# A change to a kernel

A Trainium2 kernel in raw Bass. Each change is traced through the code before it is run; then its result is given, and at the end why.

## The inputs

From the reference program:

~~~python
D_MODEL = 1024
BATCH = 1
SEQ = 128
DEPTH = 2
DEC_BATCH = 1
DEC_SEQ = 512
PAST_LEN = 128
GRID_W = 64
HGRN_HEADS = 8
HGRN_DK = 128
HGRN_DV = 128
HGRN_WIDTH = HGRN_HEADS * HGRN_DK
HGRN_CHUNK = 64
ATTN_HEADS = 16
KV_HEADS = 4
HEAD_DIM = 64
ATTN_WIDTH = ATTN_HEADS * HEAD_DIM
KV_WIDTH = KV_HEADS * HEAD_DIM
Q_BLOCK = 128
ATTN_SCALE = HEAD_DIM ** -0.5
ROPE_THETA = 10000.0
PEER_HEADS = 8
PEER_KEY_DIM = 256
PEER_HALF = PEER_KEY_DIM // 2
N_KEYS = 128
N_EXPERTS = N_KEYS * N_KEYS
PEER_TOPK = 16
PEER_BLOCK = 128
DEEPNORM_ALPHA = (2 * DEPTH) ** 0.25
DEEPNORM_BETA = (8 * DEPTH) ** -0.25
EPS = 1e-6
IN_SIZES = (HGRN_WIDTH, HGRN_WIDTH, HGRN_WIDTH, HGRN_WIDTH, HGRN_WIDTH, ATTN_WIDTH, KV_WIDTH, KV_WIDTH, D_MODEL, D_MODEL)
IN_COLS = sum(IN_SIZES)
IN_OFFSETS = tuple(np.cumsum(IN_SIZES)[:-1].tolist())
kernel_name = 'hybrid_hgrn2_gqa_peer_diffusion_step'
_drawn_inputs = setup_inputs
def setup_inputs(seed: int = 0) -> dict:
    key = jax.random.key(seed)
    ks = jax.random.split(key, 26)
    def nrm(k, shape, s):
        return jax.random.normal(k, shape, jnp.float32) * s
    D = D_MODEL
    return {
        'x_prompt': nrm(ks[0], (BATCH, SEQ, D), 1.0),
        'x_sample': nrm(ks[1], (DEC_BATCH, DEC_SEQ, D), 1.0),
        'cache_attn_k': nrm(ks[2], (DEC_BATCH, DEPTH, PAST_LEN, KV_HEADS, HEAD_DIM), 1.0),
        'cache_attn_v': nrm(ks[3], (DEC_BATCH, DEPTH, PAST_LEN, KV_HEADS, HEAD_DIM), 1.0),
        'state_hgrn': nrm(ks[4], (DEC_BATCH, DEPTH, 2, HGRN_HEADS, HGRN_DK, HGRN_DV), 0.5),
        'c': nrm(ks[5], (DEC_BATCH, D), 1.0),
        'c_ctx': nrm(ks[6], (D,), 1.0),
        'w_mod': nrm(ks[7], (DEPTH, D, 6 * D), 0.5 * D ** -0.5),
        'b_mod': nrm(ks[8], (DEPTH, 6 * D), 0.02),
        'w_in': nrm(ks[9], (DEPTH, D, IN_COLS), D ** -0.5),
        'hgrn_lb_logits': nrm(ks[10], (2, DEPTH, HGRN_WIDTH), 0.1),
        'hgrn_norm_g': 1.0 + nrm(ks[11], (DEPTH, HGRN_DV), 0.02),
        'q_norm_g': 1.0 + nrm(ks[12], (DEPTH, HEAD_DIM), 0.02),
        'k_norm_g': 1.0 + nrm(ks[13], (DEPTH, HEAD_DIM), 0.02),
        'w_branch_rec': nrm(ks[14], (DEPTH, HGRN_WIDTH, D), HGRN_WIDTH ** -0.5),
        'w_branch_att': nrm(ks[15], (DEPTH, ATTN_WIDTH, D), ATTN_WIDTH ** -0.5),
        'w_out': nrm(ks[16], (DEPTH, D, D), DEEPNORM_BETA * D ** -0.5),
        'ln1_g': 1.0 + nrm(ks[17], (DEPTH, D), 0.02),
        'ln1_b': nrm(ks[18], (DEPTH, D), 0.02),
        'ln2_g': 1.0 + nrm(ks[19], (DEPTH, D), 0.02),
        'ln2_b': nrm(ks[20], (DEPTH, D), 0.02),
        'peer_w_query': nrm(ks[21], (DEPTH, D, PEER_HEADS * PEER_KEY_DIM), D ** -0.5),
        'peer_sub_keys': nrm(ks[22], (DEPTH, PEER_HEADS, 2, N_KEYS, PEER_HALF), PEER_HALF ** -0.5),
        'peer_u': nrm(ks[23], (DEPTH, N_EXPERTS, D), D ** -0.5),
        'peer_v': nrm(ks[24], (DEPTH, N_EXPERTS, D), DEEPNORM_BETA),
    }
def setup_inputs(seed=0):
    import zlib
    import numpy as np
    out = dict(_drawn_inputs(seed))
    spreads = {}
    factors = {'cache_attn_k': 8.0,
     'cache_attn_v': 8.0,
     'state_hgrn': 8.0,
     'hgrn_norm_g': 8.0,
     'q_norm_g': 8.0,
     'k_norm_g': 7.553}
    for name, (base, spread) in spreads.items():
        noise = np.random.default_rng([zlib.crc32(name.encode()), seed]).standard_normal(out[name].shape)
        drawn = base * np.exp(spread * noise) if base else spread * noise
        out[name] = __import__('jax').numpy.asarray(drawn.astype(out[name].dtype))
    for name, factor in factors.items():
        out[name] = (out[name] * factor).astype(out[name].dtype)
    return out
~~~

## The kernel

This version passes the check below. Parts that the changes do not touch are left out, as marked.

~~~python
from contextlib import ExitStack
import numpy as np
import concourse.bass as bass
from concourse import mybir
F32 = mybir.dt.float32
U32 = mybir.dt.uint32
U8 = mybir.dt.uint8
ALU = mybir.AluOpType
ACT = mybir.ActivationFunctionType
AX = mybir.AxisListType
P = 128
DEPTH = 2
D = 1024
KD = D // P
NT = 5
T = NT * P
LAT = T - P
HALF = T // 2
HEADS = 8
KV = 4
HD = 64
QH = 16
# ... lines 23 to 29 left out
CB = 512
ALPHA = float((2 * DEPTH) ** 0.25)
EPS = 1e-6
SCALE = HD ** -0.5
# ... lines 34 to 36 left out
ROWS = 8
# ... lines 38 to 46 left out
def build(nc, ins, outs):
    with ExitStack() as ctx:
        def sb(name, shape, dt=F32):
            return ctx.enter_context(nc.sbuf_tensor(name, shape, dt))
        def sem(name):
            return ctx.enter_context(nc.semaphore(name))
        x = sb("x", [P, NT, D])
        ring = sb("ring", [P, 2, KD, CB])
        ident = sb("ident", [P, P])
        cos = sb("cos", [P, NT - 1, 32])
        sin = sb("sin", [P, NT - 1, 32])
# ... lines 58 to 60 left out
        bmod = sb("bmod", [P, DEPTH, 48])
        modv = sb("modv", [P, 48, 2])
        cond = sb("cond", [P, KD, 2])
        rows_g = sb("rows_g", [P, DEPTH, P + 2 * HD])
# ... lines 65 to 67 left out
        small = sb("small", [P, 256])
        layer_base = sb("layer_base", [P, 1])
        hT = sb("hT", [P, KD, T])
        late = sb("late", [P, 8192])
        arena = sb("arena", [P, 23552])
        banks = ctx.enter_context(nc.psum_tensor("banks", [P, 8, 512], F32))
        def pair(b, n=T):
            return banks[:, b:b + 2, :].rearrange("p a n -> p (a n)")[:, 0:n]
        def halves(b):
            return banks[:, b:b + 2, 0:HALF]
        class Region:
            def __init__(self, base, at=0):
                self.base, self.at = base, at
            def take(self, n):
                self.at += n
                assert self.at <= self.base.shape[1], (self.at, self.base.shape)
# ... lines 84 to 89 stand in the diff
        hq, hv, hk0, hk1, ksum, sc = (reg.take(T) for _ in range(6))
        hk = [hk0, hk1]
        sig = [reg.take(T) for _ in range(2)]
        gl = [r3(reg.take(NT * 129), 129) for _ in range(2)]
        pre = [r3(reg.take(NT * 129), 129) for _ in range(2)]
        E = [reg.take(T) for _ in range(2)]
        X = [reg.take(T) for _ in range(2)]
        qdec = [reg.take(T) for _ in range(2)]
        reg2 = Region(late)
        kdT = [reg2.take(T) for _ in range(2)]
        S = [r3(reg2.take(4 * P), P) for _ in range(2)]
        hnew = r3(reg2.take(2 * P), P)
        o1 = reg2.take(T)
        osq = reg2.take(T)
        tot = r3(reg2.take(2 * NT), NT)
        oattT = r3(arena[:, 0:5120], T)
        reg = Region(arena, 10240)
        qkv = r3(reg.take(NT * 1536), 1536)
# ... lines 108 to 121 stand in the diff
        sgB = [reg.take(HALF) for _ in range(2)]
        y1 = reg.take(HALF)
        y2 = reg.take(HALF)
# ... lines 125 to 134 left out
        reg = Region(late, 6144)
# ... lines 136 to 150 left out
        w_free = [sem(f"w_free{s}") for s in range(2)]
        bank_free = [sem(f"bank_free{b}") for b in range(8)]
        to_act = [sem(f"to_act{b}") for b in range(8)]
# ... lines 154 to 159 stand in the diff
        v_ready, ksum_ready, tot_ready = sem("v_ready"), sem("ksum_ready"), sem("tot_ready")
        dif_ready = [sem(f"dif_ready{b}") for b in range(2)]
        exp_ready = [sem(f"exp_ready{b}") for b in range(2)]
        e_free = [sem(f"e_free{b}") for b in range(2)]
        x_ready = [sem(f"x_ready{b}") for b in range(2)]
        kdt_ready, sc_ready, state_ready = sem("kdt_ready"), sem("sc_ready"), sem("state_ready")
        hnew_ready, hnew_sent = sem("hnew_ready"), sem("hnew_sent")
# ... lines 167 to 180 stand in the diff
        var_ready, std_ready = sem("var_ready"), sem("std_ready")
# ... lines 182 to 187 left out
        row_free = [sem(f"row_free{j}") for j in range(ROWS)]
        dots_ready, gelu_ready, wv_ready = sem("dots_ready"), sem("gelu_ready"), sem("wv_ready")
        acc_zero, acc_seen, acc_done = sem("acc_zero"), sem("acc_seen"), sem("acc_done")
        acc_free = sem("acc_free")
# ... lines 192 to 208 left out
        def _(sp):
            with sp.Fori(0, DEPTH * NB // 2) as i:
                for s in range(2):
                    sp.wait_ge(w_free[s], 1)
                    sp.sem_inc(w_free[s], -1)
# ... lines 214 to 219 left out
                         ).then_inc(stored, 16)
# ... lines 221 to 228 stand in the diff
            nc.gpsimd.memset(layer_base[:], 0.0)
            pool.wait_ge(init, INIT)
            with pool.Fori(0, DEPTH) as l:
# ... lines 232 to 237 left out
                with pool.Fori(0, HEADS) as h:
                    pool.wait_ge(pre_ready, 2)
                    pool.sem_inc(pre_ready, -2)
                    for n, (d, s) in enumerate(units):
# ... lines 242 to 244 left out
                        pool.wait_ge(e_free[n % 2], 1)
                        pool.sem_inc(e_free[n % 2], -1)
# ... lines 247 to 250 left out
                    for n, (d, to_end) in enumerate([(0, 0), (0, 1), (1, 1), (1, 0)]):
                        base = pre[d][:, :, 1 - d:129 - d]
                        ref = pre[d][:, :, 128 * to_end:128 * to_end + 1].to_broadcast([P, NT, P])
                        pool.wait_ge(e_free[n % 2], 1)
                        pool.sem_inc(e_free[n % 2], -1)
                        nc.gpsimd.tensor_tensor(r3(E[n % 2], P), base, ref, ALU.subtract
                                                ).then_inc(dif_ready[n % 2], 1)
# ... lines 258 to 269 stand in the diff
                pool.wait_ge(sk_arrived, 1)
                pool.sem_inc(sk_arrived, -1)
                nc.gpsimd.tensor_copy(skT, ring[:, B_SK % 2].rearrange("p k (a n) -> p (k a) n", n=NKEYS)[:, 0:16])
                pool.drain().then_inc(sk_ready, 1)
                pool.drain().then_inc(w_free[B_SK % 2], 1)
                phase_barrier(pool, "pool")
                with pool.Fori(0, NT) as t:
                    pool.wait_ge(idx_ready, 1)
                    pool.sem_inc(idx_ready, -1)
                    for table in ("peer_u", "peer_v"):
                        with pool.Fori(0, SLOTS // ROWS) as i:
                            for r in range(0, ROWS, STAGED):
                                for j in range(r, r + STAGED):
                                    pool.wait_ge(row_free[j], 1)
                                    pool.sem_inc(row_free[j], -1)
# ... lines 285 to 298 left out
        def _(act):
# ... lines 300 to 314 left out
            def square_root(n):
                act.wait_ge(var_ready, 1)
                act.sem_inc(var_ready, -1)
                nc.scalar.activation(small[:, 0:n], small[:, 0:n], ACT.Sqrt).then_inc(std_ready, 1)
            with act.Fori(0, DEPTH) as l:
                phase_barrier(act, "act")
                for k in range(KD):
# ... lines 322 to 324 left out
                    nc.scalar.activation(hT[:, k, 0:P], banks[:, b, 0:P], ACT.Identity,
                                         bias=modv[:, SH1 * 8 + k, 0:1], scale=modv[:, SC1 * 8 + k, 0:1]
# ... lines 327 to 337 left out
                with act.Fori(0, HEADS) as h:
# ... lines 339 to 345 left out
                    for d in range(2):
# ... lines 347 to 349 left out
                        nc.scalar.activation(hk[d].rearrange("p (a n) -> p a n", a=2), halves(b), ACT.Sigmoid,
                                             scale=-1.0).then_inc(kneg_ready, 1)
# ... lines 352 to 357 left out
                    for d in range(2):
                        c = bass.ds((l * 2 + d) * HEADS + h, 1)
                        nc.scalar.activation(gl[d][:, :, 1:129], r3(sig[d], P), ACT.Ln,
                                             bias=lbf[:, c], scale=omlb[:, c]).then_inc(log_ready, 1)
# ... lines 362 to 383 left out
                    for d in range(2):
                        act.dma_start(outs[4][bass.ds((l * 2 + d) * HEADS + h, 1)].rearrange("a p n -> p (a n)"),
                                      hnew[:, d, :]).then_inc(hnew_sent, 16)
                    act.wait_ge(to_act[4], 1)
                    act.sem_inc(to_act[4], -1)
                    nc.scalar.activation(osq, pair(4), ACT.Square).then_inc(osq_ready, 1)
# ... lines 390 to 395 left out
                act.dma_start(kpast, ins["cache_k"][bass.ds(l, 1)].rearrange("a p n -> p (a n)")).then_inc(past_full, 16)
                act.dma_start(vpast, ins["cache_v"][bass.ds(l, 1)].rearrange("a p n -> p (a n)")).then_inc(past_full, 16)
                for g in range(3 * NT):
                    b = g % 8
                    c = (1024, 0, 512)[g // NT]
# ... lines 401 to 410 stand in the diff
                for kp in range(2):
                    act.wait_ge(to_act[2 * kp], 1)
# ... lines 413 to 457 stand in the diff
                with act.Fori(0, KD):
                    for f in range(2):
                        act.wait_ge(sg_free[f], 1)
                        act.sem_inc(sg_free[f], -1)
# ... lines 462 to 501 left out
                def peer_act(t, more):
# ... lines 503 to 512 left out
                    for first, count, mine in ((0, TURNS_A, ALL_ROWS), (TURNS_A, TURNS - TURNS_A, PE_ROWS)):
                        with act.Fori(0, count) as i:
                            for n, j in enumerate(mine):
                                act.wait_ge(diag_used, 1)
                                act.sem_inc(diag_used, -1)
                                nc.scalar.activation(diag[n % DIAGS], ident[:], ACT.Copy,
                                                     scale=wv[:, bass.ds((i + first) * ROWS + j, 1)]
# ... lines 520 to 531 left out
        def _(pe):
# ... lines 533 to 547 left out
            def at(b, t):
                return banks[:, b + t // 4, t % 4 * P:(t % 4 + 1) * P]
# ... lines 550 to 558 left out
            with pe.Fori(0, DEPTH) as l:
                with pe.Fori(0, B_GATE // 2):
                    for s in range(2):
                        pe.wait_ge(w_full[s], 16)
# ... lines 563 to 574 stand in the diff
                    pe.wait_ge(bank_free[4 + b], 1)
                    pe.sem_inc(bank_free[4 + b], -1)
                    nc.tensor.transpose(banks[:, 4 + b, 0:P], x[:, 0, k * P:(k + 1) * P], ident[:]
# ... lines 578 to 582 left out
                    last.then_inc(to_dve[b], 1)
# ... lines 584 to 665 left out
                for g in range(3 * NT):
# ... lines 667 to 671 left out
                    if g % NT == NT - 1:
# ... lines 673 to 680 stand in the diff
                    for t in range(NT + 1):
                        src = qkv[:, t, 1024 + kp * P:1024 + (kp + 1) * P] if t < NT else kpast[:, kp * P:(kp + 1) * P]
                        last = nc.tensor.transpose(at(2 * kp, t), src, ident[:])
# ... lines 684 to 746 stand in the diff
                        s = (B_MIX + n) % 2
                        pe.wait_ge(w_full[s], 16)
                        pe.sem_inc(w_full[s], -16)
                        for f in range(2):
                            for c, rhs in enumerate([hT, hT, orecT, oattT]):
# ... lines 752 to 758 left out
                                last.then_inc((to_act if c < 2 else to_dve)[b], 1)
                        pe.drain().then_inc(w_free[s], 1)
# ... lines 761 to 817 left out
                with pe.Fori(0, NT) as t:
# ... lines 819 to 843 left out
                    pe.drain().then_inc(acc_free, 1)
# ... lines 845 to 847 left out
        def _(dve):
# ... lines 849 to 851 left out
            m = r3(small[:, 0:16], 8)
            V.tensor_tensor(m, z[0], z[1], ALU.max)
# ... lines 854 to 859 stand in the diff
            V.tensor_copy(masks[:].rearrange("p n i -> p (n i)"), arena[:, 0:(2 * NL + 1) * P])
# ... lines 861 to 868 left out
            V.tensor_scalar(lbf[:, 16:32], lbf[:, 16:32], LOG_FLOOR, None, ALU.add).then_inc(lb_ready, 1)
            dve.drain()
            def inverse_root(n):
                dve.drain().then_inc(var_ready, 1)
                dve.wait_ge(std_ready, 1)
                dve.sem_inc(std_ready, -1)
                V.reciprocal(small[:, 0:n], small[:, 0:n])
                dve.drain()
# ... lines 877 to 913 left out
            with dve.Fori(0, DEPTH) as l:
                with dve.Fori(0, B_GATE // 2) as i:
# ... lines 916 to 925 stand in the diff
                                    1.0, None, ALU.add)
                phase_barrier(dve, "dve")
                for k in range(KD):
                    b = k % 4
                    dve.wait_ge(to_dve[b], 1)
                    dve.sem_inc(to_dve[b], -1)
                    V.tensor_scalar(hT[:, k, P:T], banks[:, b, :], modv[:, SC1 * 8 + k, 1:2],
                                    modv[:, SH1 * 8 + k, 1:2], ALU.mult, ALU.add).then_inc(bank_free[b], 1)
                phase_barrier(dve, "dve")
                phase_barrier(dve, "dve")
                with dve.Fori(0, HEADS) as h:
# ... lines 937 to 1001 left out
                    V.tensor_tensor(r3(o1, P), r3(pair(4), P), small[:, 0:NT].unsqueeze(2).to_broadcast([P, NT, P]),
                                    ALU.mult).then_inc(bank_free[4], 1)
                    dve.drain()
                    V.tensor_tensor(r3(o1, P), r3(o1, P), rows_g[:, bass.ds(l, 1), 0:P].to_broadcast([P, NT, P]),
                                    ALU.mult)
                    dve.drain()
# ... lines 1008 to 1067 stand in the diff
                        dve.wait_ge(sg_ready[f], 1)
                        dve.sem_inc(sg_ready[f], -1)
                        dve.wait_ge(to_dve[4 * f + 2], 1)
                        dve.sem_inc(to_dve[4 * f + 2], -1)
                        V.tensor_tensor(y1, banks[:, 4 * f + 2, 0:HALF], sgA[f], ALU.mult
                                        ).then_inc(bank_free[4 * f + 2], 1)
                        dve.wait_ge(to_dve[4 * f + 3], 1)
                        dve.sem_inc(to_dve[4 * f + 3], -1)
                        V.tensor_tensor(y2, banks[:, 4 * f + 3, 0:HALF], sgB[f], ALU.mult
                                        ).then_inc(bank_free[4 * f + 3], 1)
                        dve.drain().then_inc(sg_free[f], 1)
# ... lines 1079 to 1145 left out
                def peer_dve(t, more):
                    ht = h2[:, bass.ds(t, 1), :].rearrange("p a n -> p (a n)")
                    with dve.Fori(0, TURNS) as i:
                        for j in range(ROWS):
                            dve.wait_ge(row_full[j], (((l * NT + t) * 2) * TURNS + i + 1) * 16)
                            V.scalar_tensor_tensor(grow[j], grow[j], 1.0, ht, ALU.mult, ALU.mult,
                                                   accum_out=av[:, bass.ds(i * ROWS + j, 1)]
# ... lines 1153 to 1206 left out
def rotary_tables():
# ... lines 1208 to 1210 left out
    return [np.ascontiguousarray(f(ang).astype(np.float32).reshape(NT - 1, P, 32).transpose(1, 0, 2))
            for f in (np.cos, np.sin)]
def layout(inputs):
    a = {k: np.asarray(v) for k, v in inputs.items()}
# ... lines 1215 to 1221 stand in the diff
    def block(w):
        return w.reshape(KD, P, CB).transpose(1, 0, 2).reshape(P, KD * CB)
# ... lines 1224 to 1238 left out
    cos, sin = rotary_tables()
# ... lines 1240 to 1273 left out
~~~

## The check

Each version is built for the chip and then run in the instruction-level simulator with its race detector on. The run must end, and the outputs must be finite and agree with the reference within bounds. A version can fail by a data race, a semaphore race, a deadlock, NaN or inf, wrong values, a read of memory that it has not written, or a refusal by the build. The simulator fills memory that was never written with NaN and refuses most reads of bytes that still belong to an earlier tile. The race detector takes semaphore waits and drains, with what follows from them, as order. Queue order serves between TensorE's matmuls and transposes, except in the row-tile case below; on another engine it does not order a compute instruction's write after an earlier compute instruction's read, whatever the distance. It also counts as data races, when nothing orders them, two engines on one PSUM bank and 32-partition quadrant, reads included; two matmuls from different row tiles of one tiling mode into one bank and quadrant; and two Pool instructions in which different Q7 cores both read or both write the same 16 partitions, the cores being counted from each operand's start partition. A wait on an engine's compute instruction covers its earlier compute instructions. Most reads of SBUF or PSUM bytes last written under another tensor's name are refused, padding included.

## Change 1, to the kernel above

~~~diff
--- before.py
+++ after.py
@@ -84,6 +84,7 @@
                 return self.base[:, self.at - n:self.at]
         def r3(ap, b):
             return ap.rearrange("p (a b) -> p a b", b=b)
+        modrows = arena[0:2, 0:6 * D]
         sgate = r3(arena[:, 0:5120], D)
         orecT = r3(arena[:, 5120:10240], T)
         reg = Region(arena, 10240)
@@ -108,14 +109,16 @@
         KT = r3(reg.take(2 * 768), 768)
         kpast = reg.take(256)
         vpast = reg.take(256)
-        qstage = r3(reg.take(T), P)
-        qTs = reg.take(T)
+        qTs = [reg.take(T) for _ in range(2)]
         pr = [reg.take(T) for _ in range(2)]
-        PTc = [reg.take(P) for _ in range(2)]
         reg2 = Region(late)
-        PT = [r3(reg2.take(NT * LAT), LAT) for _ in range(2)]
-        nt1 = reg2.take(1280)
-        nt2 = reg2.take(1280)
+        PT = [r3(reg2.take(T), P) for _ in range(2)]
+        onorm = reg2.take(T)
+        qstage = [r3(reg2.take(T), P) for _ in range(2)]
+        nt1 = reg2.take(NT * CB)
+        nt2 = arena[:, 0:NT * CB]
+        low = [small[:, 128 + 10 * b:138 + 10 * b] for b in range(2)]
+        psum = [small[:, 148 + 10 * b:158 + 10 * b] for b in range(2)]
         yT = r3(arena[:, 10240:15360], T)
         reg = Region(arena, 15360)
         sgA = [reg.take(HALF) for _ in range(2)]
@@ -154,6 +157,7 @@
         to_dve = [sem(f"to_dve{b}") for b in range(8)]
         left = {e: sem(f"left_{e}") for e in ("pe", "act", "dve")}
         enter = {e: sem(f"enter_{e}") for e in ("pe", "act", "dve")}
+        modrows_ready = sem("modrows_ready")
         heads_set = sem("heads_set")
         s0_full = sem("s0_full")
         kneg_ready, log_ready, pre_ready = sem("kneg_ready"), sem("log_ready"), sem("pre_ready")
@@ -167,14 +171,14 @@
         osq_ready, ms_ready, rms_ready = sem("osq_ready"), sem("ms_ready"), sem("rms_ready")
         o1_ready = sem("o1_ready")
         qkv_ready, past_full = sem("qkv_ready"), sem("past_full")
-        qkn_pool, qkn_pe, qkn_act = sem("qkn_pool"), sem("qkn_pe"), sem("qkn_act")
+        qkn_pool, kn_pe, kn_act = sem("qkn_pool"), sem("kn_pe"), sem("kn_act")
         kvnew_sent, kt_ready = sem("kvnew_sent"), sem("kt_ready")
-        qst_ready, qst_free, qts_ready = sem("qst_ready"), sem("qst_free"), sem("qts_ready")
-        max_ready = [sem(f"max_ready{b}") for b in range(2)]
-        prob_raw = [sem(f"prob_raw{b}") for b in range(2)]
+        qst_ready = [sem(f"qst_ready{b}") for b in range(2)]
+        qst_free = [sem(f"qst_free{b}") for b in range(2)]
+        low_ready = [sem(f"low_ready{b}") for b in range(2)]
         prob_ready = [sem(f"prob_ready{b}") for b in range(2)]
         pt_ready = [sem(f"pt_ready{b}") for b in range(2)]
-        pt_free = [sem(f"pt_free{b}") for b in range(2)]
+        onorm_ready = sem("onorm_ready")
         sg_ready = [sem(f"sg_ready{b}") for b in range(2)]
         sg_free = [sem(f"sg_free{b}") for b in range(2)]
         bc_ready, ln_full = sem("bc_ready"), sem("ln_full")
@@ -221,8 +225,8 @@
             sp.wait_ge(stored, 32)
         @block.gpsimd
         def _(pool):
-            for s in w_free + e_free + pt_free + sg_free + row_free + bank_free \
-                    + [qst_free, acc_free]:
+            for s in w_free + e_free + qst_free + sg_free + row_free + bank_free \
+                    + [acc_free]:
                 pool.sem_inc(s, 1)
             pool.sem_inc(hnew_sent, 32)
             pool.sem_inc(diag_used, DIAGS - 1)
@@ -258,12 +262,12 @@
                 phase_barrier(pool, "pool")
                 pool.wait_ge(qkn_pool, 1)
                 pool.sem_inc(qkn_pool, -1)
-                for kp in range(2):
-                    with pool.Fori(0, 4) as i:
-                        pool.wait_ge(qst_free, 1)
-                        pool.sem_inc(qst_free, -1)
-                        nc.gpsimd.tensor_copy(qstage, qkv[:, :, bass.ds((kp * 4 + i) * P, P)]
-                                              ).then_inc(qst_ready, 1)
+                with pool.Fori(0, QH // 4) as i:
+                    for b in range(2):
+                        pool.wait_ge(qst_free[b], 1)
+                        pool.sem_inc(qst_free[b], -1)
+                        nc.gpsimd.tensor_copy(qstage[b], qkv[:, :, bass.ds((2 * i + b) * P, P)]
+                                              ).then_inc(qst_ready[b], 1)
                 phase_barrier(pool, "pool")
                 phase_barrier(pool, "pool")
                 phase_barrier(pool, "pool")
@@ -401,10 +405,15 @@
                     act.wait_ge(to_act[b], 1)
                     act.sem_inc(to_act[b], -1)
                     nc.scalar.copy(qkv[:, g % NT, c:c + CB], banks[:, b, :]).then_inc(bank_free[b], 1)
-                act.drain().then_inc(qkv_ready, 1)
-                square_root(NT * 20)
-                act.wait_ge(qkn_act, 1)
-                act.sem_inc(qkn_act, -1)
+                    if g % NT == NT - 1:
+                        act.drain().then_inc(qkv_ready, 1)
+                    if g == NT + 1:
+                        square_root(NT * KV)
+                    if g == 2 * NT + 1:
+                        square_root(NT * 8)
+                square_root(NT * 8)
+                act.wait_ge(kn_act, 1)
+                act.sem_inc(kn_act, -1)
                 for n in range(2):
                     act.dma_start(outs[2 + n][bass.ds(l, 1)].rearrange("a p n -> p (a n)"),
                                   qkv[:, 0, 1024 + 256 * n:1280 + 256 * n]).then_inc(kvnew_sent, 16)
@@ -413,45 +422,48 @@
                     act.sem_inc(to_act[2 * kp], -1)
                     nc.scalar.copy(KT[:, kp, :], pair(2 * kp, 768)).then_inc(bank_free[2 * kp], 1)
                     act.drain().then_inc(kt_ready, 1)
-                for kp in range(2):
-                    with act.Fori(0, 4) as i:
-                        act.wait_ge(to_act[6], 1)
-                        act.sem_inc(to_act[6], -1)
-                        nc.scalar.copy(qTs, pair(6)).then_inc(bank_free[6], 1)
-                        act.drain().then_inc(qts_ready, 1)
-                        def probs(u):
-                            n = P if u % NT == 0 else T
-                            act.wait_ge(max_ready[u % 2], 1)
-                            act.sem_inc(max_ready[u % 2], -1)
-                            nc.scalar.activation(pr[u % 2][:, 0:n], pair(2 * (u % 2), n), ACT.Exp,
-                                                 bias=small[:, 128 + u % 2:129 + u % 2], scale=SCALE,
-                                                 accum_out=small[:, 130 + u % 2:131 + u % 2]
-                                                 ).then_inc(prob_raw[u % 2], 1)
-                            act.drain().then_inc(bank_free[2 * (u % 2)], 1)
-                        def evacuate(u):
-                            half, qt = divmod(u, NT)
+                def queries(b):
+                    act.wait_ge(to_act[4], 1)
+                    act.sem_inc(to_act[4], -1)
+                    nc.scalar.copy(qTs[b], pair(4)).then_inc(bank_free[4], 1)
+                    act.sem_inc(qst_free[b], 1)
+                def exponentials(b, u):
+                    n = P if u % NT == 0 else T
+                    act.wait_ge(low_ready[u % 2], 1)
+                    act.sem_inc(low_ready[u % 2], -1)
+                    nc.scalar.activation(pr[u % 2][:, 0:n], pair(2 * (u % 2), n), ACT.Exp,
+                                         bias=low[b][:, u:u + 1], scale=-1.0, accum_out=psum[b][:, u:u + 1]
+                                         ).then_inc(prob_ready[u % 2], 1)
+                def deliver(p):
+                    act.wait_ge(to_act[4], 1)
+                    act.sem_inc(to_act[4], -1)
+                    nc.scalar.copy(oattT[:, bass.ds(p, 1), :].rearrange("p a n -> p (a n)"), pair(4)
+                                   ).then_inc(bank_free[4], 1)
+                def att_pair(b, before, more):
+                    for u in range(2 * NT):
+                        if u % 2 == 0:
                             act.wait_ge(to_act[4], 1)
                             act.sem_inc(to_act[4], -1)
-                            if qt == 0:
-                                act.wait_ge(pt_free[half], 1)
-                                act.sem_inc(pt_free[half], -1)
-                                nc.scalar.copy(PTc[half], banks[:, 4, 0:P]).then_inc(bank_free[4], 1)
-                            else:
-                                nc.scalar.copy(PT[half][:, :, (qt - 1) * P:qt * P], r3(pair(4), P)
-                                               ).then_inc(bank_free[4], 1)
-                            if qt == NT - 1:
-                                act.drain().then_inc(pt_ready[half], 1)
-                        for u in range(2 * NT):
-                            probs(u)
-                            if u:
-                                evacuate(u - 1)
-                        evacuate(2 * NT - 1)
-                        act.wait_ge(to_act[6], 1)
-                        act.sem_inc(to_act[6], -1)
-                        nc.scalar.copy(oattT[:, bass.ds(kp * 4 + i, 1), 0:P].rearrange("p a n -> p (a n)"),
-                                       banks[:, 7, 0:P])
-                        nc.scalar.copy(oattT[:, bass.ds(kp * 4 + i, 1), P:T].rearrange("p a n -> p (a n)"),
-                                       banks[:, 6, :]).then_inc(bank_free[6], 1)
+                            n = 1 if u % NT == 0 else NT
+                            nc.scalar.copy(PT[0][:, 0:n, :], r3(pair(4, n * P), P)).then_inc(bank_free[4], 1)
+                            act.drain().then_inc(pt_ready[0], 1)
+                        if u + 2 < 2 * NT:
+                            exponentials(b, u + 2)
+                        elif more:
+                            exponentials(1 - b, u + 2 - 2 * NT)
+                        if u == 1 and before is not None:
+                            deliver(before)
+                        if u == 5 and more:
+                            queries(1 - b)
+                queries(0)
+                for u in range(2):
+                    exponentials(0, u)
+                att_pair(0, None, True)
+                with act.Fori(0, QH // 4 - 1) as i:
+                    att_pair(1, 2 * i, True)
+                    att_pair(0, 2 * i + 1, True)
+                att_pair(1, QH // 2 - 2, False)
+                deliver(QH // 2 - 1)
                 act.wait_ge(kvnew_sent, 32)
                 act.sem_inc(kvnew_sent, -32)
                 phase_barrier(act, "act")
@@ -563,12 +575,19 @@
                         pe.sem_inc(w_full[s], -16)
                         pe.wait_ge(bank_free[s], 1)
                         pe.sem_inc(bank_free[s], -1)
-                        for c in range(4):
-                            for k in range(KD):
-                                last = nc.tensor.matmul(banks[:, s, 2 * c:2 * c + 2], ring[:, s, k, c * P:(c + 1) * P],
-                                                        cond[:, k, :], start=k == 0, stop=k == KD - 1)
+                        for k in range(KD):
+                            last = nc.tensor.matmul(banks[0:2, s, :], cond[:, k, :], ring[:, s, k, :],
+                                                    start=k == 0, stop=k == KD - 1)
                         last.then_inc(to_dve[s], 1)
                         pe.drain().then_inc(w_free[s], 1)
+                pe.wait_ge(modrows_ready, 1)
+                pe.sem_inc(modrows_ready, -1)
+                pe.wait_ge(bank_free[2], 1)
+                pe.sem_inc(bank_free[2], -1)
+                for m in range(48):
+                    last = nc.tensor.transpose(banks[:, 2, 2 * m:2 * m + 2], modrows[:, m * P:(m + 1) * P],
+                                               ident[0:2, 0:2])
+                last.then_inc(to_dve[2], 1)
                 phase_barrier(pe, "pe")
                 for k in range(KD):
                     b = k % 4
@@ -673,8 +692,12 @@
                         pe.drain().then_inc(w_free[s], 1)
                 pe.wait_ge(past_full, 32)
                 pe.sem_inc(past_full, -32)
-                pe.wait_ge(qkn_pe, 1)
-                pe.sem_inc(qkn_pe, -1)
+                pe.wait_ge(kn_pe, 1)
+                pe.sem_inc(kn_pe, -1)
+                for b in (1, 3):
+                    pe.wait_ge(bank_free[b], 1)
+                    pe.sem_inc(bank_free[b], -1)
+                    pe.sem_inc(bank_free[b], 1)
                 for kp in range(2):
                     pe.wait_ge(bank_free[2 * kp], 1)
                     pe.sem_inc(bank_free[2 * kp], -1)
@@ -684,63 +707,89 @@
                     last.then_inc(to_act[2 * kp], 1)
                 pe.wait_ge(kt_ready, 2)
                 pe.sem_inc(kt_ready, -2)
-                for kp in range(2):
-                    with pe.Fori(0, 4):
-                        pe.wait_ge(qst_ready, 1)
-                        pe.sem_inc(qst_ready, -1)
-                        pe.wait_ge(bank_free[6], 1)
-                        pe.sem_inc(bank_free[6], -1)
-                        for t in range(NT):
-                            last = nc.tensor.transpose(at(6, t), qstage[:, t, :], ident[:])
-                        last.then_inc(to_act[6], 1)
-                        pe.drain().then_inc(qst_free, 1)
-                        pe.wait_ge(qts_ready, 1)
-                        pe.sem_inc(qts_ready, -1)
-                        def score(u):
-                            half, qt = divmod(u, NT)
-                            rows = slice(64 * half, 64 * half + 64)
-                            b = 2 * (u % 2)
-                            pe.wait_ge(bank_free[b], 1)
-                            pe.sem_inc(bank_free[b], -1)
-                            lhs = qTs[rows, qt * P:(qt + 1) * P]
-                            if qt == 0:
-                                last = nc.tensor.matmul(banks[:, b, 0:P], lhs, KT[rows, kp, 0:P], start=True, stop=True)
-                            else:
-                                nc.tensor.matmul(banks[:, b, :], lhs, KT[rows, kp, P:T], start=True, stop=True)
-                                last = nc.tensor.matmul(banks[:, b + 1, 0:P], lhs, KT[rows, kp, T:T + P],
-                                                        start=True, stop=True)
-                            last.then_inc(to_dve[b], 1)
-                        def turn(u):
-                            pe.wait_ge(prob_ready[u % 2], 1)
-                            pe.sem_inc(prob_ready[u % 2], -1)
-                            pe.wait_ge(bank_free[4], 1)
-                            pe.sem_inc(bank_free[4], -1)
-                            for j in range(1 if u % NT == 0 else NT):
-                                last = nc.tensor.transpose(at(4, j), pr[u % 2][:, j * P:(j + 1) * P], ident[:])
-                            last.then_inc(to_act[4], 1)
-                        def weigh(half):
-                            rows = slice(64 * half, 64 * half + 64)
-                            c = 1280 + (2 * kp + half) * HD
-                            pe.wait_ge(pt_ready[half], 1)
-                            pe.sem_inc(pt_ready[half], -1)
-                            if half == 0:
-                                pe.wait_ge(bank_free[6], 1)
-                                pe.sem_inc(bank_free[6], -1)
-                            nc.tensor.matmul(banks[rows, 7, 0:P], qkv[:, 0, c:c + HD], PTc[half], start=True, stop=True)
-                            for j in range(NT):
-                                lhs = qkv[:, j + 1, c:c + HD] if j < NT - 1 else vpast[:, c - 1280:c - 1280 + HD]
-                                last = nc.tensor.matmul(banks[rows, 6, :], lhs, PT[half][:, j, :],
-                                                        start=j == 0, stop=j == NT - 1)
-                            last.then_inc(pt_free[half], 1)
-                        score(0)
-                        for u in range(2 * NT):
-                            if u + 1 < 2 * NT:
-                                score(u + 1)
-                            turn(u)
-                            if u == NT + 1:
-                                weigh(0)
-                        weigh(1)
-                        pe.drain().then_inc(to_act[6], 1)
+                def queries(b):
+                    pe.wait_ge(qst_ready[b], 1)
+                    pe.sem_inc(qst_ready[b], -1)
+                    pe.wait_ge(bank_free[4], 1)
+                    pe.sem_inc(bank_free[4], -1)
+                    for t in range(NT):
+                        last = nc.tensor.transpose(at(4, t), qstage[b][:, t, :], ident[:])
+                    last.then_inc(to_act[4], 1)
+                def score(b, u):
+                    half, qt = divmod(u, NT)
+                    rows = slice(64 * half, 64 * half + 64)
+                    c = 2 * (u % 2)
+                    lhs = qTs[b][rows, qt * P:(qt + 1) * P]
+                    if qt == 0:
+                        last = nc.tensor.matmul(banks[:, c, 0:P], lhs, KT[rows, b, 0:P], start=True, stop=True)
+                    else:
+                        nc.tensor.matmul(banks[:, c, :], lhs, KT[rows, b, P:T], start=True, stop=True)
+                        last = nc.tensor.matmul(banks[:, c + 1, 0:P], lhs, KT[rows, b, T:T + P], start=True, stop=True)
+                    last.then_inc(to_dve[c], 1)
+                def turn(u):
+                    pe.wait_ge(prob_ready[u % 2], 1)
+                    pe.sem_inc(prob_ready[u % 2], -1)
+                    pe.wait_ge(bank_free[4], 1)
+                    pe.sem_inc(bank_free[4], -1)
+                    for j in range(1 if u % NT == 0 else NT):
+                        last = nc.tensor.transpose(at(4, j), pr[u % 2][:, j * P:(j + 1) * P], ident[:])
+                    last.then_inc((to_act, to_dve)[u % 2][4], 1)
+                def weigh(b, u):
+                    half, qt = divmod(u, NT)
+                    pe.wait_ge(pt_ready[u % 2], 1)
+                    pe.sem_inc(pt_ready[u % 2], -1)
+                    out = at(6, qt)[:, half * HD:(half + 1) * HD]
+                    c = 1280 + (2 * b + half) * HD
+                    if qt == 0:
+                        last = nc.tensor.matmul(out, PT[u % 2][:, 0, :], qkv[:, 0, c:c + HD], start=True, stop=True)
+                    for j in range(NT if qt else 0):
+                        v = qkv[:, j + 1, c:c + HD] if j < NT - 1 else vpast[:, c - 1280:c - 1280 + HD]
+                        last = nc.tensor.matmul(out, PT[u % 2][:, j, :], v, start=j == 0, stop=j == NT - 1)
+                    if u == 2 * NT - 1:
+                        last.then_inc(to_dve[6], 1)
+                def output():
+                    pe.wait_ge(bank_free[4], 1)
+                    pe.sem_inc(bank_free[4], -1)
+                    for t in range(NT):
+                        last = nc.tensor.transpose(at(4, t), onorm[:, t * P:(t + 1) * P], ident[:])
+                    last.then_inc(to_act[4], 1)
+                def att_pair(b, before, more):
+                    for u in range(2 * NT):
+                        turn(u)
+                        if u + 2 < 2 * NT:
+                            score(b, u + 2)
+                        elif more:
+                            score(1 - b, u + 2 - 2 * NT)
+                        if u == 1 and before:
+                            pe.wait_ge(onorm_ready, 1)
+                            pe.sem_inc(onorm_ready, -1)
+                            output()
+                        if u == 5 and more:
+                            queries(1 - b)
+                        if u:
+                            weigh(b, u - 1)
+                        elif before:
+                            weigh(1 - b, 2 * NT - 1)
+                for b in (0, 2, 6):
+                    pe.wait_ge(bank_free[b], 1)
+                    pe.sem_inc(bank_free[b], -1)
+                queries(0)
+                pe.wait_ge(bank_free[4], 1)
+                pe.sem_inc(bank_free[4], -1)
+                pe.sem_inc(bank_free[4], 1)
+                for u in range(2):
+                    score(0, u)
+                att_pair(0, False, True)
+                with pe.Fori(0, QH // 4 - 1):
+                    att_pair(1, True, True)
+                    att_pair(0, True, True)
+                att_pair(1, True, False)
+                weigh(1, 2 * NT - 1)
+                pe.wait_ge(onorm_ready, 1)
+                pe.sem_inc(onorm_ready, -1)
+                output()
+                for b in (0, 2, 6):
+                    pe.sem_inc(bank_free[b], 1)
                 phase_barrier(pe, "pe")
                 with pe.Fori(0, KD // 2):
                     for n in range(2):
@@ -854,6 +903,7 @@
             dve.drain()
             for j in range(DEPTH):
                 V.tensor_tensor(z[j], z[j], m, ALU.subtract).then_inc(lb_shifted, j)                    if j else V.tensor_tensor(z[j], z[j], m, ALU.subtract)
+            V.tensor_scalar(rows_g[:, :, P:P + HD], rows_g[:, :, P:P + HD], -SCALE, None, ALU.mult)
             dve.wait_ge(lb_exped, 1)
             V.tensor_tensor(m, z[0], z[1], ALU.add)
             V.memset(lbf[:, 0:16], LOG_FLOOR)
@@ -916,10 +966,14 @@
                     for s in range(2):
                         dve.wait_ge(to_dve[s], 1)
                         dve.sem_inc(to_dve[s], -1)
-                        V.tensor_tensor(
-                            modv[:, bass.ds((2 * i + s) * 4, 4), :], r3(banks[:, s, 0:8], 2),
-                            bmod[:].rearrange("p l m -> p (l m)")[:, bass.ds(l * 48 + (2 * i + s) * 4, 4)]
-                            .unsqueeze(2).to_broadcast([P, 4, 2]), ALU.add).then_inc(bank_free[s], 1)
+                        V.tensor_copy(modrows[:, bass.ds((2 * i + s) * CB, CB)], banks[0:2, s, :]
+                                      ).then_inc(bank_free[s], 1)
+                dve.drain().then_inc(modrows_ready, 1)
+                dve.wait_ge(to_dve[2], 1)
+                dve.sem_inc(to_dve[2], -1)
+                V.tensor_tensor(modv[:], r3(banks[:, 2, 0:96], 2),
+                                bmod[:, bass.ds(l, 1), :].rearrange("p a m -> p (a m)").unsqueeze(2)
+                                .to_broadcast([P, 48, 2]), ALU.add).then_inc(bank_free[2], 1)
                 dve.drain()
                 for part in (SC1, SC2):
                     V.tensor_scalar(modv[:, part * 8:part * 8 + 8, :], modv[:, part * 8:part * 8 + 8, :],
@@ -1008,60 +1062,75 @@
                     V.tensor_tensor(r3(o1, P), r3(o1, P), sgate[:, :, bass.ds(h * P, P)], ALU.mult
                                     ).then_inc(o1_ready, 1)
                 phase_barrier(dve, "dve")
-                dve.wait_ge(qkv_ready, 1)
-                dve.sem_inc(qkv_ready, -1)
-                for t in range(NT):
-                    V.tensor_tensor(nt1, qkv[:, t, 0:1280], qkv[:, t, 0:1280], ALU.mult)
-                    dve.drain()
-                    V.tensor_reduce(small[:, 20 * t:20 * t + 20], r3(nt1, HD), AX.X, ALU.add)
-                    dve.drain()
-                V.tensor_scalar(small[:, 0:100], small[:, 0:100], 1.0 / HD, EPS, ALU.mult, ALU.add)
-                inverse_root(100)
-                for t in range(NT):
-                    v = r3(qkv[:, t, 0:1280], HD)
-                    V.tensor_tensor(v, v, small[:, 20 * t:20 * t + 20].unsqueeze(2).to_broadcast([P, 20, HD]), ALU.mult)
-                    dve.drain()
-                    V.tensor_tensor(v[:, 0:QH], v[:, 0:QH],
-                                    rows_g[:, bass.ds(l, 1), P:P + HD].to_broadcast([P, QH, HD]), ALU.mult)
-                    V.tensor_tensor(v[:, QH:20], v[:, QH:20],
-                                    rows_g[:, bass.ds(l, 1), P + HD:P + 2 * HD].to_broadcast([P, KV, HD]), ALU.mult)
-                    dve.drain()
-                    if t:
-                        c, s = (y[:, t - 1:t, :].to_broadcast([P, 20, 32]) for y in (cos, sin))
-                        a, b = r3(nt1, HD), r3(nt2, HD)
-                        V.tensor_tensor(a[:, :, 0:32], v[:, :, 0:32], c, ALU.mult)
-                        V.tensor_tensor(a[:, :, 32:64], v[:, :, 0:32], s, ALU.mult)
-                        V.tensor_tensor(b[:, :, 0:32], v[:, :, 32:64], s, ALU.mult)
-                        V.tensor_tensor(b[:, :, 32:64], v[:, :, 32:64], c, ALU.mult)
-                        dve.drain()
-                        V.tensor_tensor(v[:, :, 0:32], a[:, :, 0:32], b[:, :, 0:32], ALU.subtract)
-                        V.tensor_tensor(v[:, :, 32:64], a[:, :, 32:64], b[:, :, 32:64], ALU.add)
-                for s in (qkn_pool, qkn_pe, qkn_act):
-                    dve.drain().then_inc(s, 1)
-                for kp in range(2):
-                    with dve.Fori(0, 4):
-                        def highest(u):
-                            b = 2 * (u % 2)
-                            dve.wait_ge(to_dve[b], 1)
-                            dve.sem_inc(to_dve[b], -1)
-                            c = small[:, 128 + u % 2:129 + u % 2]
-                            V.reduce_max(c, pair(b, P if u % NT == 0 else T), AX.X)
-                            dve.drain()
-                            V.tensor_scalar(c, c, -SCALE, None, ALU.mult).then_inc(max_ready[u % 2], 1)
-                        def normalise(u):
-                            n = P if u % NT == 0 else T
-                            dve.wait_ge(prob_raw[u % 2], 1)
-                            dve.sem_inc(prob_raw[u % 2], -1)
-                            c = small[:, 130 + u % 2:131 + u % 2]
-                            V.reciprocal(c, c)
-                            dve.drain()
-                            V.tensor_scalar(pr[u % 2][:, 0:n], pr[u % 2][:, 0:n], c, None, ALU.mult
-                                            ).then_inc(prob_ready[u % 2], 1)
-                        for u in range(2 * NT):
-                            highest(u)
-                            if u:
-                                normalise(u - 1)
-                        normalise(2 * NT - 1)
+                for c, heads, gain in ((1024, KV, P + HD), (0, 8, P), (512, 8, P)):
+                    n = heads * HD
+                    dve.wait_ge(qkv_ready, 1)
+                    dve.sem_inc(qkv_ready, -1)
+                    v = qkv[:, :, c:c + n].rearrange("p t (h d) -> p t h d", d=HD)
+                    a, b = (y[:, 0:NT * n].rearrange("p (t h d) -> p t h d", t=NT, d=HD) for y in (nt1, nt2))
+                    V.tensor_tensor(a, v, v, ALU.mult)
+                    dve.drain()
+                    V.tensor_reduce(small[:, 0:NT * heads], r3(nt1[:, 0:NT * n], HD), AX.X, ALU.add)
+                    dve.drain()
+                    V.tensor_scalar(small[:, 0:NT * heads], small[:, 0:NT * heads], 1.0 / HD, EPS, ALU.mult, ALU.add)
+                    inverse_root(NT * heads)
+                    V.tensor_tensor(v, v, r3(small[:, 0:NT * heads], heads).unsqueeze(3)
+                                    .to_broadcast([P, NT, heads, HD]), ALU.mult)
+                    dve.drain()
+                    V.tensor_tensor(v, v, rows_g[:, bass.ds(l, 1), gain:gain + HD].unsqueeze(2)
+                                    .to_broadcast([P, NT, heads, HD]), ALU.mult)
+                    dve.drain()
+                    lat = v[:, 1:NT]
+                    cs, sn = (y[:].unsqueeze(2).to_broadcast([P, NT - 1, heads, 32]) for y in (cos, sin))
+                    V.tensor_tensor(a[:, 1:NT, :, 0:32], lat[:, :, :, 0:32], cs, ALU.mult)
+                    V.tensor_tensor(a[:, 1:NT, :, 32:64], lat[:, :, :, 0:32], sn, ALU.mult)
+                    V.tensor_tensor(b[:, 1:NT, :, 0:32], lat[:, :, :, 32:64], sn, ALU.mult)
+                    V.tensor_tensor(b[:, 1:NT, :, 32:64], lat[:, :, :, 32:64], cs, ALU.mult)
+                    dve.drain()
+                    V.tensor_tensor(lat[:, :, :, 0:32], a[:, 1:NT, :, 0:32], b[:, 1:NT, :, 0:32], ALU.subtract)
+                    V.tensor_tensor(lat[:, :, :, 32:64], a[:, 1:NT, :, 32:64], b[:, 1:NT, :, 32:64], ALU.add)
+                    dve.drain()
+                    if c == 1024:
+                        dve.drain().then_inc(kn_pe, 1)
+                        dve.drain().then_inc(kn_act, 1)
+                dve.drain().then_inc(qkn_pool, 1)
+                def lowest(b, u):
+                    c = 2 * (u % 2)
+                    dve.wait_ge(to_dve[c], 1)
+                    dve.sem_inc(to_dve[c], -1)
+                    V.tensor_reduce(low[b][:, u:u + 1], pair(c, P if u % NT == 0 else T), AX.X, ALU.min
+                                    ).then_inc(low_ready[u % 2], 1)
+                def normalise(b):
+                    dve.wait_ge(to_dve[6], 1)
+                    dve.sem_inc(to_dve[6], -1)
+                    V.reciprocal(psum[b], psum[b])
+                    dve.drain()
+                    V.tensor_tensor(onorm.rearrange("p (t h d) -> p t h d", t=NT, d=HD),
+                                    pair(6).rearrange("p (t h d) -> p t h d", t=NT, d=HD),
+                                    psum[b].rearrange("p (h t) -> p t h", h=2).unsqueeze(3)
+                                    .to_broadcast([P, NT, 2, HD]), ALU.mult).then_inc(onorm_ready, 1)
+                def att_pair(b, before, more):
+                    for u in range(2 * NT):
+                        if u % 2:
+                            dve.wait_ge(to_dve[4], 1)
+                            dve.sem_inc(to_dve[4], -1)
+                            n = 1 if u % NT == 0 else NT
+                            V.tensor_copy(PT[1][:, 0:n, :], r3(pair(4, n * P), P)).then_inc(bank_free[4], 1)
+                            dve.drain().then_inc(pt_ready[1], 1)
+                        if u + 2 < 2 * NT:
+                            lowest(b, u + 2)
+                        elif more:
+                            lowest(1 - b, u + 2 - 2 * NT)
+                        if u == 0 and before:
+                            normalise(1 - b)
+                for u in range(2):
+                    lowest(0, u)
+                att_pair(0, False, True)
+                with dve.Fori(0, QH // 4 - 1):
+                    att_pair(1, True, True)
+                    att_pair(0, True, True)
+                att_pair(1, True, False)
+                normalise(1)
                 phase_barrier(dve, "dve")
                 with dve.Fori(0, KD) as n:
                     for f in range(2):
@@ -1215,7 +1284,7 @@
     w_in = a["w_in"]
     off = np.cumsum([0, 1024, 1024, 1024, 1024, 1024, 1024, 256, 256, 1024, 1024])
     hq, hff, hfb, hi, hg, aq, ak, av, ga, gb = (w_in[:, :, off[n]:off[n + 1]] for n in range(10))
-    order = [h for kp in range(2) for i in range(4) for h in (8 * kp + i, 8 * kp + 4 + i)]
+    order = [h for i in range(4) for kp in range(2) for h in (8 * kp + i, 8 * kp + 4 + i)]
     aq = aq.reshape(DEPTH, D, QH, HD)[:, :, order].reshape(DEPTH, D, D)
     watt = a["w_branch_att"].reshape(DEPTH, QH, HD, D)[:, order].reshape(DEPTH, D, D)
     sk = a["peer_sub_keys"].transpose(0, 4, 1, 2, 3).reshape(DEPTH, P, 2048)
~~~

### Trace

1. The diff, hunk by hunk.
 - Layout: `modrows` = arena[0:2, 0:6144]. `qTs`, `qstage` are doubled, `PT` is 2x640, `onorm` is new, `nt2` = arena[:, 0:2560], and `low`/`psum` = small 128..167.
 - Semaphores: `modrows_ready`, `kn_pe`, `kn_act`, `onorm_ready` and `low_ready` are new; `qst_*` become pairs; `max_ready`, `prob_raw`, `pt_free` and `qts_ready` go.
 - Pool: 4 trips x 2 copies into `qstage[b]`.
 - ACT: `qkv_ready` three times, three square roots, and `queries`, `exponentials`, `deliver`.
 - PE: modulation with cond stationary and 48 transposes into bank 2; waits on banks 1, 3; attention pipelined over banks 0-7.
 - DVE: gain scaled by -SCALE, norms by column group, `lowest`, `normalise`.
 - Host: head order.

2. Space. `arena`: 10240+7680+1536+512+1280+1280 = 22528, under 23552. KT and kpast keep their offsets. `late`: 1280+640+1280+2560 = 5760, under 8192. `small` ends at 168 of 256, and norms use at most 40 columns, clear of 128.

3. Modulation. `matmul(banks[0:2, s, :], cond[:, k, :], ring[:, s, k, :])` gives [2,512], one bank. The trips cover (2i+s)*512 up to 6144, as the old 48 columns of `modv` imply. Transpose m puts [2,128] into bank 2 columns 2m, 2m+1, 96 in all, and column m*128+p lands at modv[p, m], as before. `dve.drain().then_inc(modrows_ready, 1)` orders the write before PE. `bank_free[2]` is taken by PE and returned by the DVE add. Could modrows overwrite live arena data in layer 1? Its first write waits on `to_dve[s]`, which covers all earlier PE work. The PEER tail of ACT and Pool is left out; its consumers are PE and DVE as far as printed. No fault is shown.

4. Does `hnew` (late 2304..2559) still feed its output DMA when Pool writes `qstage[0]` (late 1920..2559)? The old PT[0] covered the same bytes and none of the printed old attention lines waits for `hnew_sent`, so an ordering wait must lie earlier, in lines left out. Pool comes after ACT's `qkv_ready` and the barrier, so it probably inherits that wait. `nt1` covers old `osq`, and `nt2` covers `sgate`; both have readers before the barrier. `deliver` overwrites `nt2` bytes only after `qkn_pool`, Pool, PE.

5. Semaphore `qkv_ready`: can the second increment meet the first wait? ACT increments at g=4, then at g=6 waits `var_ready`, which DVE posts after its decrement; the second increment is at g=9. The third, at g=14, follows the root at g=11. The order is strict. `var_ready` follows three times with n = 20, 40, 40, matching `NT * heads`. DVE touches columns 1024:1280 while ACT writes 0:1024, so no bytes are shared.

6. Banks at the K transposes. `kn_pe` no longer covers all ACT evacuations. `at(2*kp, t)` reaches banks 1 and 3 for t=4,5. `for b in (1, 3): pe.wait_ge(bank_free[b], 1)` covers g=9 and g=11. Banks 5 and 7 have no wait of their own: `queries(0)` waits `qst_ready[0]`, after `qkn_pool`, after the third `qkv_ready` drain. That orders them.

7. Operand shapes. Rotary operands are [P,4,heads,32] with strides 1536/64/1 and a broadcast of 32/0/1; three free dims fit the three 3-D patterns of TENSOR_TENSOR that the Trainium skill gives in "DVE: scalar operands, raw-bit mode, write accounting and state across instructions". `normalise` reads one PSUM operand, and `psum` as strides 1,5,0. Each dependent DVE step has a drain between.

8. Steady attention, pair p, b. u=0: PE turn(0) waits prob_ready[0] and bank 4, incs to_act[4]; score(b,2); weigh(1-b,9) incs to_dve[6]. ACT copies PT[0], frees 4, then exponentials(2) waits low_ready[0]. DVE lowest(2), then normalise(1-b). u=1: turn(1) to DVE, score(3), PE waits `onorm_ready`, output, weigh(b,0). DVE frees bank 4 after copying PT[1]; ACT does exponentials(3), then deliver. u=5: queries on both PE and ACT, on ACT after exponentials(7). u=8, 9: scores 0, 1 of the next pair. Each wait has a supplier that does not wait on it.

9. Reuse without `bank_free` for banks 0 and 2: score(u+2) follows turn(u), whose `prob_ready` wait follows exp(u), which follows lowest(u). Both readers are done. That wait also separates row tiles: u=4 (rows 0-63) and u=6 (rows 64-127) share bank 0, with u=4 complete. `pr[u%2]` is rewritten only after `low_ready` from a score issued after turn(u).

10. PT[0] is rewritten at u+2 after to_act[4] from turn(u+2), later than weigh(u) on PE. PT[1] of u=9 is read by weigh at u=0 of the next pair, and rewritten after turn(1). `onorm` is rewritten after to_dve[6], later than `output`. Bank 6/7 is rewritten by weigh(b,0) only after `onorm_ready`. psum[b] is rewritten after a `low_ready` posted later than normalise on DVE.

11. Does start=True in weigh harm neighbours? The Trainium skill's "PSUM — Partial Sum Buffer" says bits, not data, are cleared across the bank. Each group of five matmuls ends before the next starts, so finished data stays.

12. `qTs[1-b]`: score(1-b,0) follows turn(6), whose bank_free[4] wait is met by the ACT copy of queries. At the start the wait/-1/+1 on bank 4 does this. `act.sem_inc(qst_free[b], 1)` is not tied to the copy, but `qstage` is read by PE, already covered by to_act[4]. Queries per layer: b=0 1+3, b=1 1+3, equal to Pool's 4 each, and `qst_free` ends at 1.

13. Last trip: pairs 1+6+1 = 8; delivered 2i, 2i+1; 6; 7. PE makes weigh(1,9), DVE normalise(1), output, deliver(7). Banks 0, 2, 6 are returned by PE after their readers have been waited for.

14. Values. q carries -1/8, so scores are -s/8; the min is the negated max, and exp(-x + low) is at most 1, with 1 reached, so psum is at least about 1. The rows_g scaling is once, over both layers, outside the loop. Pair 2i+b holds heads 8b+i, 8b+4+i, KV heads 2b, 2b+1, matching `KT[rows, b]` and c; `watt` uses the same order. psum index half*5+qt matches "(h t)".

15. Forecast: no fault found. The riskiest new access is the score write into banks 0-3 without `bank_free`, closed by `pe.wait_ge(prob_ready[u % 2], 1)`; next come arena and `late` overlaps whose prior waits are left out. A pass is expected.

Verdict before the run: it passes the check (chance of passing: 82 in 100).

### Result

The version failed with a data race.

~~~text
RaceCondition: Single-core race (core 0)
WRITE(late) without proper synchronization with prior op READ(late) that updates hnew_sent to 16, but this WRITE only waited on hnew_sent >= 0 since its last clear or decrement (256 increments before that are not counted). The prior op is SDMA packets on HWDGE queue of Activation (qActDynamicHW) engines 0,1,2,3,4,5,6,7,8,9,10,11,12,13,14,15 (#44 on engine 0).
Prior Instruction I-725 : ACT DMACopy out=[dt.float32@out_4_set:R[Activation_tmp_602][[128, 128], [1, 128]], R64[Activation_bcreg1_lo:Activation_bcreg1_hi]] in=[dt.float32@late_set+2304:[[8192, 128], [1, 128]], R64[Activation_bcreg1_lo:Activation_bcreg1_hi]] queue=qActDynamicHW mode=Copy oob_is_err=True cce_op=AluOpType.bypass single_packet=False ant_dge_precooked=True  update:S[hnew_sent]+=16
Current Instruction I-228 :  PL TensorCopy out=[dt.float32@late_set+1920:[[8192, 128], [1, 640]]] in=[dt.float32@arena_set:R[Pool_tmp_237][[23552, 128], [1536, 5], [1, 128]]]  update:S[qst_ready0]++1
~~~

## Trying a fix

The prior op reads `late` from 2304 for 128 columns: the ACT DMA that sends `hnew` with `.then_inc(hnew_sent, 16)`. The current op is Pool's copy into `qstage[0]`, columns 1920 to 2559. Step 4 saw the overlap and wrongly assumed an inherited wait: the message counts none since the last decrement. The 256 earlier increments are the initial 32 and seven heads' 32; the eighth head's DMAs are uncovered. The old writer of these bytes, `PT`, likely followed `past_full`, whose DMAs queue behind the `hnew` reads; `qstage = [r3(reg2.take(T), P) for _ in range(2)]` brings in a write that does not. Pool must wait for both DMAs, 32, leaving the count for the next layer. Moving tiles would keep that dependence indirect. `qstage[1]` starts at 2560, and no other new tile covers `hnew`.

~~~diff
--- before.py
+++ after.py
@@ -263,4 +263,5 @@
                 pool.wait_ge(qkn_pool, 1)
                 pool.sem_inc(qkn_pool, -1)
+                pool.wait_ge(hnew_sent, 32)
                 with pool.Fori(0, QH // 4) as i:
                     for b in range(2):
~~~

After the eighth head's decrement only its two DMAs raise the count, from 0 to 32, so the wait covers both reads before the first write of `qstage[0]`. The count stays for the next layer's first head, likely behind Pool's later barriers, so no decrement should overtake the wait. The risk is a left-out consumer of `hnew_sent`, or a later fault, for instance `modrows` over PEER data in layer 1. A pass is more likely than not. Chance of passing: 82 in 100.

The patched version passed the check.

The run confirms that a wait for both `hnew` DMAs closes the race; it was not run on a chip. The patch cures the fault and keeps the change. That each head takes the count down before its own two DMAs, and that the last count stays for the next layer, rests on left-out lines. "Moving tiles would keep that dependence indirect" is too strong: `qstage` placed after `nt1`, from 5760, with `nt1` kept at 3200, would avoid `hnew`. "Pool must wait for both DMAs" is too strict as well: a wait that follows the completion of the later `kpast` and `vpast` loads would likely order the copy too.

## Why change 1 failed

A compute instruction's write over bytes that an ACT DMA reads needs in its own chain of waits that DMA's completion, or the completion of a later DMA queued behind it on every ring that it uses; ACT's drains and barriers do not supply it. Before the change, the copies that filled the tile came after PE's results, and PE had waited for the later loads on the same queue. Within one ring a later packet's write follows an earlier packet's read, which likely protected them.

On a chip, nothing orders the Pool write after the DMA's read. The DMA page of the Trainium skill gives the full completion count as the ordering available, so a late DMA could store query data as state. The QKV phase leaves it much time; corruption there is not run.

The trace in hindsight. Step 4 closed on an invention: "an ordering wait must lie earlier", which Pool "probably inherits". From the safety of the old tile it inferred a wait in the left-out lines, and then carried that wait to a different engine through `qkv_ready` and the barrier.

The printed lines offered another protection to test first. ACT issues the `kpast` and `vpast` loads after the `hnew` DMAs, and PE waits for `past_full` before the K transposes. That this is what satisfied the checker before is likely, not shown.

Pool's copy waits for DVE's `qkn_pool`, and the printed DVE lines wait for no `past_full`. Following that chain would have shown the gap. Step 15 ranked the writes to banks 0 to 3 above the `late` overlaps, where the real risk lay. The patched version gives Pool the wait that step 4 supposed it had.

To carry over. When a buffer is moved onto bytes that an outgoing DMA reads, follow the new compute writer's own waits back to that DMA's completion, or to that of a later DMA queued behind it on every ring that it uses, because a drain or barrier of the issuing engine, or a wait that protected a different writer, need not cover it.
